# A change to a kernel

A Trainium2 kernel in Tile. Each change is traced through the code before it is run; then its result is given, and at the end why.

## The inputs

From the reference program:

~~~python
D_MODEL = 1024
BATCH = 1
SEQ = 512
DEPTH = 2
N_META = 16
CHUNK = 64
SUB = 16
RET_HEADS = 4
RET_DK = 128
RET_DV = 128
GLA_HEADS = 4
GLA_DK = 64
GLA_DV = 128
GLA_GATE_RANK = 16
GLA_TAU = 16.0
D_FF = 2816
CONV_W = 3
ROPE_BASE = 10000.0
EPS = 1e-6
RET_QK = RET_HEADS * RET_DK
RET_V = RET_HEADS * RET_DV
GLA_QK = GLA_HEADS * GLA_DK
GLA_V = GLA_HEADS * GLA_DV
D_MIX = RET_V + GLA_V
IN_SPLITS = (RET_QK, RET_QK, RET_V, RET_V, GLA_QK, GLA_QK, GLA_V, GLA_V, GLA_GATE_RANK)
IN_WIDTH = 2 * RET_QK + 2 * RET_V + 2 * GLA_QK + 2 * GLA_V + GLA_GATE_RANK
kernel_name = "hybrid_retention_gla_convffn"
_drawn_inputs = setup_inputs
def setup_inputs(seed: int = 0) -> dict:
    key = jax.random.key(seed)
    ks = jax.random.split(key, 18)
    nrm = lambda k, shape, s: jax.random.normal(k, shape, jnp.float32) * s
    gain = lambda k, shape: 1.0 + 0.02 * jax.random.normal(k, shape, jnp.float32)
    return {
        "x": nrm(ks[0], (BATCH, SEQ, D_MODEL), 1.0),
        "meta_tokens": nrm(ks[1], (N_META, D_MODEL), 1.0),
        "pre_mix_norm": gain(ks[2], (DEPTH, D_MODEL)),
        "w_in": nrm(ks[3], (DEPTH, D_MODEL, IN_WIDTH), D_MODEL ** -0.5),
        "gla_gate_w2": nrm(ks[4], (DEPTH, GLA_GATE_RANK, GLA_QK), GLA_GATE_RANK ** -0.5),
        "gla_gate_b": nrm(ks[5], (DEPTH, GLA_QK), 0.1),
        "ret_norm_w": gain(ks[6], (DEPTH, RET_V)),
        "gla_norm_w": gain(ks[7], (DEPTH, GLA_V)),
        "w_out": nrm(ks[8], (DEPTH, D_MIX, D_MODEL), D_MIX ** -0.5),
        "post_mix_norm": gain(ks[9], (DEPTH, D_MODEL)),
        "pre_ffn_norm": gain(ks[10], (DEPTH, D_MODEL)),
        "ffn_up": nrm(ks[11], (DEPTH, D_MODEL, 2 * D_FF), D_MODEL ** -0.5),
        "ffn_conv_w": nrm(ks[12], (DEPTH, CONV_W, 2 * D_FF), CONV_W ** -0.5),
        "ffn_conv_b": nrm(ks[13], (DEPTH, 2 * D_FF), 0.02),
        "ffn_down": nrm(ks[14], (DEPTH, D_FF, D_MODEL), D_FF ** -0.5),
        "post_ffn_norm": gain(ks[15], (DEPTH, D_MODEL)),
    }
def setup_inputs(seed=0):
    import zlib
    import numpy as np
    out = dict(_drawn_inputs(seed))
    spreads = {}
    factors = {'ret_norm_w': 2.885, 'gla_norm_w': 3.08, 'post_ffn_norm': 2.822}
    for name, (base, spread) in spreads.items():
        noise = np.random.default_rng([zlib.crc32(name.encode()), seed]).standard_normal(out[name].shape)
        drawn = base * np.exp(spread * noise) if base else spread * noise
        out[name] = __import__('jax').numpy.asarray(drawn.astype(out[name].dtype))
    for name, factor in factors.items():
        out[name] = (out[name] * factor).astype(out[name].dtype)
    return out
~~~

## The kernel

This version passes the check below. Parts that the changes do not touch are left out, as marked.

~~~python
import math
from contextlib import ExitStack
import concourse.bass as bass
import concourse.tile as tile
from concourse import mybir
from concourse._compat import with_exitstack
F16 = mybir.dt.float16
F32 = mybir.dt.float32
U8 = mybir.dt.uint8
AF = mybir.ActivationFunctionType
ALU = mybir.AluOpType
P = 128
NMETA = 16
SEQ = 512
L = NMETA + SEQ
D = 1024
KD = D // P
DEPTH = 2
INW = 3600
DFF = 2816
KF = DFF // P
NH = 4
EPS = 1e-6
TAU = 16.0
ROPE_BASE = 10000.0
CHUNKS = [(0, 128), (128, 128), (256, 128), (384, 128), (512, 16)]
HALF = 256
SPLIT = 232
WN = max(272, L - SPLIT)
LEVELS = [1, 2, 4, 8, 16, 32, 64]
SX = 8.0
SW = 128.0
SA = 8.0
IXW = 1.0 / (SX * SW)
IW = 1.0 / SW
TICK = 2
STAGES = 4
UNITS = 10
SLOTS = 41
AHEAD = 10
LEAD = 7
ULEAD = 5
MIX = (3, 7)
WARM = 20
IAW = 1.0 / (SA * SW)
C_RQ, C_RK, C_RV, C_RG, C_GQ, C_GK, C_GV, C_GR, C_GA = 0, 512, 1024, 1536, 2048, 2304, 2560, 3072, 3584
R_PRE, R_POST, R_PREF, R_POSTF, R_RET, R_GLA, R_GB = 0, 16, 32, 48, 64, 72, 80
NROW = 84
TILES = [("ga", 0)] + [(nm, h) for nm, n in (("gk", 2), ("gq", 2), ("gv", 4)) for h in range(n)]
TILES += [(nm, 2 * i + j) for i in range(2) for nm in ("rk", "rq", "rv") for j in range(2)]
TILES += [(nm, h) for nm in ("gr", "rg") for h in range(4)]
KPARTS = ((0, 8), (8, 8), (16, 6))
class Block:
    def __init__(self, kern, src, nk, c0, w):
        self.kern, self.src, self.nk, self.c0, self.w = kern, src, nk, c0, w
        self.unit = self.st = None
    def load(self):
        st = self.st = self.kern.stage.tile([P, self.nk, self.w], F32, tag="stage", name="st")
        self.kern.nc.sync.dma_start(st, self.src[:, self.c0 : self.c0 + self.w].rearrange("(k p) c -> p k c", p=P))
    def fetch(self):
        if self.unit is not None:
            return
        nc = self.kern.nc
        if self.st is None:
            self.load()
        st = self.st
        if self.w < 64:
            self.unit = self.kern.wpool.tile([P, self.nk, 2, self.w], F16, tag="unit", name="unit")
            u = self.unit.rearrange("p k i c -> p i k c")
        else:
            u = self.unit = self.kern.wpool.tile([P, 2, self.nk, self.w], F16, tag="unit", name="unit")
        nc.scalar.activation(u[:, 0], st, AF.Copy, scale=SW)
        nc.vector.scalar_tensor_tensor(out=u[:, 1], in0=st, scalar=SW, in1=u[:, 0], op0=ALU.mult, op1=ALU.subtract)
class Kern:
    def __init__(self, ctx, tc, a):
        self.tc, self.nc, self.a = tc, tc.nc, a
        nc = self.nc
        pool = lambda name, bufs, **kw: ctx.enter_context(tc.tile_pool(name=name, bufs=bufs, **kw))
        self.const = pool("const", 1)
        self.stage = pool("stage", STAGES)
        self.wpool = pool("wpool", UNITS)
        self.gen = pool("gen", SLOTS)
        self.small = pool("small", 4)
        self.pmm = pool("pmm", 3, space=bass.MemoryType.PSUM)
        self.pmx = pool("pmx", 5, space=bass.MemoryType.PSUM)
        self.bg = []
        self.rate = 1
    def spawn(self, gen):
        self.bg.append(gen)
    def tick(self, n=1):
        for _ in range(n):
            i = 0
            while i < len(self.bg):
                try:
                    if next(self.bg[i]) is None:
                        break
                    i += 1
                except StopIteration:
                    self.bg.pop(i)
    def finish(self, gen):
        if gen in self.bg:
            self.bg.remove(gen)
        for _ in gen:
            pass
    def drain(self):
        while self.bg:
            self.tick(TICK)
    def g(self, shape, dt=F32, name="g"):
        return self.gen.tile(shape, dt, tag="g", name=name)
    def sm(self, shape, name, dt=F32, bufs=None):
        return self.small.tile(shape, dt, tag=name, name=name, **({"bufs": bufs} if bufs else {}))
    def mm(self, shape, name="mm"):
        return self.pmm.tile(shape, F32, tag="mm", name=name)
    def mx(self, shape, name="mx"):
        return self.pmx.tile(shape, F32, tag="mx", name=name)
    def constants(self):
        nc, a, c = self.nc, self.a, self.const
        self.ident = c.tile([P, P], F32, name="ident")
        self.ones = c.tile([P, P], F32, name="ones")
        self.mhalf = c.tile([P, 8], F32, name="mhalf")
        self.par = c.tile([P, NROW], F32, name="par")
        self.pars = c.tile([P, 48], F32, name="pars")
        self.cvec = c.tile([P, 4 * 88], F32, name="cvec")
        nc.gpsimd.memset(self.ones, 1.0)
        nc.gpsimd.memset(self.mhalf, -0.5)
        nc.sync.dma_start(self.ident, a["c_ident"])
    def first_gains(self, r0):
        nc = self.nc
        pt = self.mx([P, 16], "ptc")
        nc.tensor.transpose(pt, r0[:16, :], self.ident[:16, :16])
        nc.vector.tensor_copy(self.par[:, 0:16], pt)
        nc.vector.tensor_scalar(out=self.pars[:, 0:16], in0=pt, scalar1=SX, scalar2=None, op0=ALU.mult)
    def gains(self):
        nc, a = self.nc, self.a
        rows = [self.g([P, P], F32, "rows") for i in range(5)]
        for nm, off in (("post_mix_norm", R_POST), ("pre_ffn_norm", R_PREF), ("post_ffn_norm", R_POSTF),
                        ("ret_norm_w", R_RET), ("gla_norm_w", R_GLA), ("gla_gate_b", R_GB)):
            n = 2 * a[nm].shape[1] // P
# ... lines 139 to 144 left out
        pt = self.mx([P, 512], "ptc")
# ... lines 146 to 153 left out
    def mixer_constants(self):
        nc, a, c = self.nc, self.a, self.const
        self.mask = c.tile([P, len(LEVELS), 64], U8, name="mask")
        mf = self.g([P, len(LEVELS), 64], F32, "maskf")
        nc.sync.dma_start(mf, a["c_mask"].rearrange("p (l c) -> p l c", l=len(LEVELS)))
        nc.gpsimd.tensor_copy(out=self.mask, in_=mf)
        self.decay = c.tile([P, 2, NH, 5], F32, name="decay")
        nc.sync.dma_start(self.decay, a["c_decay"])
        yield
    def tables(self):
        nc, a = self.nc, self.a
        self.cosT = self.g([P, L], F32, "cosT")
        self.sinT = self.g([P, L], F32, "sinT")
        self.tri = self.g([P, P], F32, "tri")
        nc.sync.dma_start(self.cosT, a["c_cos"])
        nc.sync.dma_start(self.sinT, a["c_sin"])
        nc.sync.dma_start(self.tri, a["c_tri"])
        yield
    def rstd(self, ss, n, scale, eps, w=P):
        nc = self.nc
        t = self.sm([P, 8], "rs_t")
        r = self.sm([P, 8], "rs_r")
        if not isinstance(eps, float):
            nc.vector.tensor_tensor(out=t[:w, :n], in0=ss, in1=eps, op=ALU.add)
        else:
            nc.vector.tensor_scalar(out=t[:w, :n], in0=ss, scalar1=scale, scalar2=eps, op0=ALU.mult, op1=ALU.add)
        nc.gpsimd.tensor_tensor(out=r[:w, :n], in0=t[:w, :n], in1=self.mhalf[:w, :n], op=ALU.pow)
        return r
    def split(self, dst, src, n0, n1):
        self.nc.scalar.activation(dst[:, 0, n0:n1], src, AF.Copy)
        self.nc.vector.tensor_tensor(out=dst[:, 1, n0:n1], in0=src, in1=dst[:, 0, n0:n1], op=ALU.subtract)
    def token_rstd(self, acc, n0, n1, out):
        nc = self.nc
        n = n1 - n0
        nk = next(i for i in range(1, 9) if n % i == 0 and n // i <= P)
        w = n // nk
        st = self.mx([P, 8], "nst")
        for i in range(nk):
            nc.tensor.matmul(st[:w, i : i + 1], acc[:, i * w : (i + 1) * w], self.ones[:, :1], start=True, stop=True)
        r = self.rstd(st[:w, :nk], nk, 1.0 / D, EPS, w)
# ... lines 194 to 199 left out
        out.append(bc)
    def sumsq(self, acc, k, src, n, last):
        nc = self.nc
        if k == 0:
            nc.scalar.activation(acc[:, :n], src, AF.Square)
        else:
            sq = self.sm([P, WN], "sq", bufs=3)
            nc.scalar.activation(sq[:, :n], src, AF.Square)
            eng = nc.vector if last else nc.gpsimd
            eng.tensor_tensor(out=acc[:, :n], in0=acc[:, :n], in1=sq[:, :n], op=ALU.add)
    def norms(self, m, acc, xh, n0, n1, rpost, rpre):
        nc = self.nc
        n = n1 - n0
# ... lines 213 to 233 left out
    def product(self, ps, units, rhs, n0, n1):
        nc = self.nc
        n = n1 - n0
        tot = len(units)
        for i, ((w, kk), x) in enumerate(zip(units, rhs)):
            nc.tensor.matmul(ps[:, :n], w[:, 0, kk, :], x[:, 0, n0:n1], start=i == 0, stop=False)
            nc.tensor.matmul(ps[:, :n], w[:, 0, kk, :], x[:, 1, n0:n1], start=False, stop=False)
            nc.tensor.matmul(ps[:, :n], w[:, 1, kk, :], x[:, 0, n0:n1], start=False, stop=i == tot - 1)
            if i % 8 == 7 and i + 1 < tot:
                self.tick(self.rate)
    def load_x(self):
        nc, a = self.nc, self.a
        self.xh = [self.g([P, 2, L], F16, "xh") for _ in range(KD)]
        self.h = self.const.tile([P, KD, L], F32, name="h")
        self.ss = self.const.tile([P, 10], F32, name="ss")
        nc.vector.memset(self.ss, 1.0)
        self.xs = []
        for t, (c0, w) in enumerate(CHUNKS):
            xt = [self.g([P, 512], F32, "xt") for _ in range(2)]
            for i in range(2):
                sl = slice(512 * i, 512 * (i + 1))
                if t == 0:
                    nc.sync.dma_start(xt[i][:NMETA, :], a["meta_tokens"][:, sl])
                    nc.sync.dma_start(xt[i][NMETA:, :], a["x"][0, : P - NMETA, sl])
                else:
                    nc.sync.dma_start(xt[i][:w, :], a["x"][0, c0 - NMETA : c0 - NMETA + w, sl])
            self.xs.append(xt)
            if t == 1:
                rows = self.g([P, P], F32, "rows")
                nc.sync.dma_start(rows[:16, :], a["pre_mix_norm"].rearrange("l (t p) -> (l t) p", p=P))
                for j in range(2):
                    self.blocks[j].load()
        for j in range(2, 4):
            self.blocks[j].load()
        return rows
    def start(self):
        nc = self.nc
        rows = self.load_x()
        first = self.const.tile([P, 8], F32, name="first")
        nc.scalar.activation(first, self.mhalf, AF.Square)
        wu = self.mx([P, P], "warm")
        for _ in range(WARM):
            nc.tensor.matmul(wu, self.ones, self.ones, start=True, stop=True)
        ys = [[self.g([P, 512], F32, "yt") for _ in range(2)] for _ in range(2)]
        for t in range(2):
            self.squares(t, ys[t])
        r = [self.row_rstd(t) for t in range(2)]
        self.first_gains(rows)
        self.blocks[0].fetch()
        for t in range(2):
            nc.scalar.activation(ys[t][0], self.xs[t][0], AF.Copy, scale=r[t][:, 0:1])
            nc.vector.tensor_scalar(out=ys[t][1], in0=self.xs[t][1], scalar1=r[t][:, 0:1], scalar2=None, op0=ALU.mult)
        self.blocks[1].fetch()
        for k in range(KD):
            self.first_part(k, ys, 0, 2, 0, HALF)
            if k in MIX:
                self.blocks[2 + MIX.index(k)].fetch()
    def squares(self, t, y):
        nc = self.nc
        w = CHUNKS[t][1]
        for i in range(2):
            x, acc = self.xs[t][i][:w], self.ss[:w, 2 * t + i : 2 * t + i + 1]
            if i:
                nc.vector.scalar_tensor_tensor(out=y[i][:w], in0=x, scalar=1.0, in1=x, op0=ALU.mult, op1=ALU.mult, accum_out=acc)
            else:
                nc.scalar.activation(y[i][:w], x, AF.Square, accum_out=acc)
    def row_rstd(self, t):
        s = self.sm([P, 1], "sst")
        self.nc.vector.tensor_tensor(out=s, in0=self.ss[:, 2 * t : 2 * t + 1], in1=self.ss[:, 2 * t + 1 : 2 * t + 2], op=ALU.add)
        return self.rstd(s, 1, 1.0 / D, EPS)
    def first_part(self, k, ys, t0, t1, n0, n1):
        nc = self.nc
        n = n1 - n0
        pt = self.mx([P, WN], "ptx")
        for t in range(t0, t1):
            c0, w = CHUNKS[t]
            nc.tensor.transpose(pt[:, c0 - n0 : c0 - n0 + w], ys[t - t0][k // 4][:w, k % 4 * P : (k % 4 + 1) * P], self.ident[:w, :w])
        gain = self.pars[:, R_PRE + k : R_PRE + k + 1]
        nc.scalar.activation(self.xh[k][:, 0, n0:n1], pt[:, :n], AF.Copy, scale=gain)
        nc.vector.scalar_tensor_tensor(out=self.xh[k][:, 1, n0:n1], in0=pt[:, :n], scalar=gain,
                                       in1=self.xh[k][:, 0, n0:n1], op0=ALU.mult, op1=ALU.subtract)
    def first_xh(self, t0, t1, n0, n1):
        nc = self.nc
        ys = []
# ... lines 318 to 330 left out
    def raw_h(self):
        nc = self.nc
        for t0, t1, n0, n1 in [(0, 2, 0, HALF), (2, 5, HALF, L)]:
            for k in range(KD):
                if k % 4 == 0:
                    yield
                pt = self.mx([P, WN], "pth")
                for t in range(t0, t1):
                    c0, w = CHUNKS[t]
                    nc.tensor.transpose(pt[:, c0 - n0 : c0 - n0 + w], self.xs[t][k // 4][:w, k % 4 * P : (k % 4 + 1) * P], self.ident[:w, :w])
                nc.scalar.activation(self.h[:, k, n0:n1], pt[:, : n1 - n0], AF.Copy)
    def plan(self):
        a = self.a
        self.blocks, self.key = [], {}
        def add(key, *args):
            self.key[key] = len(self.blocks)
            self.blocks.append(Block(self, *args))
# ... lines 348 to 364 left out
    def block(self, *key, ahead=AHEAD):
        i = self.key[key]
        for j in range(i, min(len(self.blocks), i + ahead)):
            self.blocks[j].fetch()
        return self.blocks[i].unit
    def project(self, u, evac, half, base=0):
        n0, n1 = ((base, SPLIT), (SPLIT, L))[half]
        ps = self.mm([P, WN], "pj")
        self.product(ps, [(u, k) for k in range(KD)], self.xh, n0, n1)
        evac(ps[:, : n1 - n0], n0, n1)
    def project_rank(self, u, out, half):
        nc = self.nc
        n0, n1 = ((0, SPLIT), (SPLIT, L))[half]
        ps = self.mm([P, WN], "pj")
        n = n1 - n0
        for k in range(KD):
            nc.tensor.matmul(ps[:32, :n], u[:, k, :, :], self.xh[k][:, 0, n0:n1], start=k == 0, stop=False)
            nc.tensor.matmul(ps[:16, :n], u[:, k, 0, :], self.xh[k][:, 1, n0:n1], start=False, stop=k == KD - 1)
        nc.scalar.activation(out[:, n0:n1], ps[:32, :n], AF.Copy, scale=IXW)
    def vt_evac(self, vt):
        return lambda ps, n0, n1: self.nc.scalar.activation(vt[:, n0:n1], ps, AF.Copy, scale=IXW)
    def v_natural(self, vt, ret):
        nc = self.nc
        vn = self.g([P, 4, P], F32, "vn")
        vnt = self.sm([16, P], "vnt", bufs=6)
        pt = self.mx([P, 4, P], "ptv")
        pt2 = self.mx([P, P], "ptv2")
        for j in range(4):
            nc.tensor.transpose(pt[:, j, :], vt[:, j * P : (j + 1) * P], self.ident)
        nc.tensor.transpose(pt2[:16, :], vt[:, 512:528], self.ident)
        if ret is None:
            nc.scalar.activation(vn, pt, AF.Copy)
            nc.scalar.activation(vnt, pt2[:16, :], AF.Copy)
        else:
            up = self.decay[:, 0, ret, :]
            for j in range(4):
                nc.scalar.activation(vn[:, j, :], pt[:, j, :], AF.Copy, scale=up[:, j : j + 1])
            nc.scalar.activation(vnt, pt2[:16, :], AF.Copy, scale=up[:16, 4:5])
        return lambda j: vn[:, j, :] if j < 4 else vnt
    def k_natural(self, kT):
        nc = self.nc
        kn = self.g([P, 4, P], F32, "kn")
        pt = self.mx([P, 4, P], "ptk")
        for j in range(4):
            nc.tensor.transpose(pt[:, j, :], kT[:, j * P : (j + 1) * P], self.ident)
        nc.scalar.activation(kn, pt, AF.Copy)
        return kn
    def head_out(self, intra, qT, sn, vn, wcol, gate, slot, hd):
        nc = self.nc
        ret = hd is not None
        o = self.mx([P, 4, P], "o")
        o2 = self.mx([P, P], "o2")
        for i in range(5):
            c0, wi = CHUNKS[i]
            dst = o[:, i, :] if i < 4 else o2[:wi, :]
            nc.tensor.matmul(dst, intra(i), vn(i), start=True, stop=i == 0)
            if i:
                nc.tensor.matmul(dst, qT[:, c0 : c0 + wi], sn[:, i - 1, :], start=False, stop=True)
        yield
        mv = self.sm([P, 5, 2], "mv")
        nc.gpsimd.memset(mv[:, 4, :], 1.0)
        for i in range(5):
            wi = CHUNKS[i][1]
            src = o[:, i, :] if i < 4 else o2[:wi, :]
            st = self.sm([P, 6], "bst", bufs=8)
            nc.vector.bn_stats(out=st[:wi], in_=src)
            nc.vector.bn_aggr(out=mv[:wi, i, :], in_=st[:wi])
        if ret:
            r = self.rstd(mv[:, :, 1], 5, 1.0, self.decay[:, 1, hd, :])
        else:
            q = self.sm([P, 5], "ms")
            nc.vector.tensor_tensor(out=q, in0=mv[:, :, 0], in1=mv[:, :, 0], op=ALU.mult)
            nc.vector.tensor_tensor(out=q, in0=q, in1=mv[:, :, 1], op=ALU.add)
            r = self.rstd(q, 5, 1.0, EPS * 64.0)
        yield
        on = self.g([P, 4, P], F32, "on")
        ont = self.sm([16, P], "ont", bufs=8)
        onv = lambda i: on[:, i, :] if i < 4 else ont
        for i in range(5):
            wi = CHUNKS[i][1]
            src = o[:, i, :] if i < 4 else o2[:wi, :]
            if ret:
                nc.vector.tensor_scalar(out=onv(i), in0=src, scalar1=mv[:wi, i, 0:1], scalar2=r[:wi, i : i + 1],
                                        op0=ALU.subtract, op1=ALU.mult)
            else:
                nc.vector.tensor_scalar(out=onv(i), in0=src, scalar1=r[:wi, i : i + 1], scalar2=None, op0=ALU.mult)
        while gate[0] is None:
            yield "waits"
        merged = self.merged[slot] = self.g([P, 2, L], F16, "merged")
        for t0, t1, n0, n1 in [(0, 2, 0, HALF), (2, 5, HALF, L)]:
            yield
            pt = self.mx([P, WN], "pto")
            for t in range(t0, t1):
                c0, w = CHUNKS[t]
                nc.tensor.transpose(pt[:, c0 - n0 : c0 - n0 + w], onv(t), self.ident[:w, :w])
            t = self.sm([P, WN], "tmp")
            n = n1 - n0
            nc.vector.scalar_tensor_tensor(out=t[:, :n], in0=pt[:, :n], scalar=self.par[:, wcol : wcol + 1], in1=gate[0][:, n0:n1],
                                           op0=ALU.mult, op1=ALU.mult)
            self.split(merged, t[:, :n], n0, n1)
    def rope(self, ps, dst, n0, n1):
        nc = self.nc
        n = n1 - n0
        b = self.sm([P, WN], "tmp")
        nc.vector.tensor_tensor(out=dst[:, n0:n1], in0=ps, in1=self.cosT[:, n0:n1], op=ALU.mult)
        nc.scalar.activation(b[0:64, :n], ps[64:128], AF.Copy)
        nc.scalar.activation(b[64:128, :n], ps[0:64], AF.Copy)
        nc.vector.tensor_tensor(out=b[:, :n], in0=b[:, :n], in1=self.sinT[:, n0:n1], op=ALU.mult)
        nc.gpsimd.tensor_tensor(out=dst[:, n0:n1], in0=dst[:, n0:n1], in1=b[:, :n], op=ALU.add)
    def ret_scores(self, kT, qT, res):
        nc = self.nc
        dg = self.g([P, 4, P], F32, "dgr")
        dt = self.sm([16, 16], "dgrt", bufs=4)
        ps, pst = self.mx([P, 4, P], "rs"), self.mx([P, 16], "rst")
        for c in range(4):
            nc.tensor.matmul(ps[:, c, :], kT[:, c * P : (c + 1) * P], qT[:, c * P : (c + 1) * P], start=True, stop=True)
        nc.tensor.matmul(pst[:16, :], kT[:, 512:528], qT[:, 512:528], start=True, stop=True)
        nc.vector.tensor_tensor(out=dg, in0=ps, in1=self.tri[:, None, :].to_broadcast([P, 4, P]), op=ALU.mult)
        nc.vector.tensor_tensor(out=dt, in0=pst[:16, :], in1=self.tri[:16, :16], op=ALU.mult)
        yield
        res["kn"] = self.k_natural(kT)
        res["in"] = lambda i: dg[:, i, :] if i < 4 else dt
        yield
    def ret_states(self, kn, vn, res):
        nc = self.nc
        sn = res["sn"] = self.g([P, 4, P], F32, "sn")
        ps = self.mx([P, P], "kv")
        for c in range(4):
            nc.tensor.matmul(ps, kn[:, c, :], vn(c), start=c == 0, stop=True, skip_group_check=c > 0)
            nc.scalar.activation(sn[:, c, :], ps, AF.Copy)
            if c % 2:
                yield
    def gla_states(self, kn, tot, vn, res):
        nc = self.nc
        sn = res["sn"] = self.g([P, 4, P], F32, "sn")
        ps = self.mx([P, 4, P], "kv")
        for c in range(4):
            for h in range(2):
                hs = slice(64 * h, 64 * h + 64)
                nc.tensor.matmul(ps[hs, c, :], kn[:, c, hs], vn[h](c), start=True, stop=True)
        nc.scalar.activation(sn[:, 0, :], ps[:, 0, :], AF.Copy)
        yield
        for c in range(1, 4):
            nc.vector.scalar_tensor_tensor(out=sn[:, c, :], in0=sn[:, c - 1, :], scalar=tot[:, c : c + 1], in1=ps[:, c, :], op0=ALU.mult, op1=ALU.add)
        yield
    def gla_decay(self, l, gaT, pr, res):
        nc = self.nc
        col = R_GB + 2 * l + pr
        bias = self.par[:, col : col + 1]
        nb = self.g([P, L], F32, "nl")
        e = self.g([P, L], F32, "ne")
        for n0, n1 in ((0, SPLIT), (SPLIT, L)):
            z = self.mx([P, WN], "z")
            zz = z[:, : n1 - n0]
            nc.tensor.matmul(zz, self.w2[:, pr * P : (pr + 1) * P], gaT[:, n0:n1], start=True, stop=True)
            nc.scalar.activation(e[:, n0:n1], zz, AF.Abs, bias=bias)
            nc.vector.tensor_scalar(out=nb[:, n0:n1], in0=zz, scalar1=bias, scalar2=0.0, op0=ALU.add, op1=ALU.min)
        yield
        nc.scalar.activation(e, e, AF.Exp, scale=-1.0)
        nc.scalar.activation(e, e, AF.Ln, bias=1.0)
        nc.vector.tensor_tensor(out=nb, in0=nb, in1=e, op=ALU.subtract)
        yield
        a = res["a"] = self.g([P, L], F32, "a")
        nc.scalar.activation(a, nb, AF.Exp, scale=0.25 / TAU)
        nc.scalar.activation(a, a, AF.Square)
        nc.scalar.activation(a, a, AF.Square)
        yield
    def level_scores(self, li, x, dg, dt):
        nc = self.nc
        lv = LEVELS[li]
        v = lambda t: t.rearrange("p (b two l) -> p b two l", two=2, l=lv)
        pbs = [self.mx([P, 512], "lps") for _ in range(2)]
        for c in range(5 if lv <= 8 else 4):
            c0, w = CHUNKS[c]
# ... lines 539 to 544 left out
        for h in range(2):
            pb = pbs[h]
            ps, pst = pb[:, :256].rearrange("p (c t) -> p c t", c=4), pb[:16, 256:264]
            if lv == 64:
                nc.vector.copy_predicated(dg[h][:, :, 64:128], self.mask[:, li, None, :].to_broadcast([P, 4, 64]), ps)
            else:
                o4 = dg[h].rearrange("p c (b two l) -> p c b two l", two=2, l=lv)[:, :, :, 1, :]
                m4 = self.mask[:, li, None, :].rearrange("p o (b l) -> p o b l", l=lv).to_broadcast([P, 4, 64 // lv, lv])
                nc.vector.copy_predicated(o4, m4, ps.rearrange("p c (b l) -> p c b l", l=lv))
            if lv <= 8:
                o4 = dt[:, h].rearrange("p (b two l) -> p b two l", two=2, l=lv)[:, :, 1, :]
                m4 = self.mask[:16, li, :8].rearrange("p (b l) -> p b l", l=lv)
                nc.vector.copy_predicated(o4, m4, pst.rearrange("p (b l) -> p b l", l=lv))
    def gla_scores(self, kq, a, res):
        nc = self.nc
        kT, qT = kq[:, 0, :], kq[:, 1, :]
        dg = [self.g([P, 4, P], F32, "dg") for _ in range(2)]
        dt = self.sm([16, 2, 16], "dgt", bufs=2)
        idb = self.ident[:, None, :].to_broadcast([P, 4, P])
        for h in range(2):
            hs = slice(64 * h, 64 * h + 64)
            ps = self.mx([P, 4, P], "d0")
            for c in range(4):
                nc.tensor.matmul(ps[:, c, :], kT[hs, c * P : (c + 1) * P], qT[hs, c * P : (c + 1) * P], start=True, stop=True)
            nc.vector.tensor_tensor(out=dg[h], in0=ps, in1=idb, op=ALU.mult)
            ptl = self.mx([P, 16], "ptl")
            nc.tensor.matmul(ptl[:16, :], kT[hs, 512:528], qT[hs, 512:528], start=True, stop=True)
            nc.vector.tensor_tensor(out=dt[:, h], in0=ptl[:16], in1=self.ident[:16, :16], op=ALU.mult)
        yield
        nc.vector.tensor_tensor(out=qT, in0=qT, in1=a, op=ALU.mult)
        tots = self.g([P, L], F32, "tots")
        tot, toff = a, 0
        xs = {}
        for step in range(len(LEVELS) + 1):
            if step < len(LEVELS):
                lv = LEVELS[step]
                n = L if lv <= 8 else 512
                nb = n // (2 * lv)
                v = lambda t: t.rearrange("p (b two l) -> p b two l", two=2, l=lv)
                x = xs[step] = self.g([P, 2, n], F16, "lvx")
                k0 = v(kT[:, :n])
                p0, b0, t0, l0 = [list(d) for d in k0.ap]
                both = bass.AP(tensor=k0.tensor, offset=k0.offset, ap=[p0, b0, [L + lv, 2], l0])
                nc.scalar.activation(v(x[:, 0]), both, AF.Copy)
                nc.vector.tensor_tensor(out=v(x[:, 1]), in0=both, in1=v(x[:, 0]), op=ALU.subtract)
                t2 = tot[:, : n // lv].rearrange("p (b two) -> p b two", two=2)
                nc.gpsimd.tensor_tensor(out=k0[:, :, 0, :], in0=k0[:, :, 0, :], in1=t2[:, :, 1:2].to_broadcast([P, nb, lv]), op=ALU.mult)
                q1 = v(qT[:, :n])[:, :, 1, :]
                nc.vector.tensor_tensor(out=q1, in0=q1, in1=t2[:, :, 0:1].to_broadcast([P, nb, lv]), op=ALU.mult)
                tn = tots[:, toff : toff + nb]
                toff += nb
                nc.vector.tensor_tensor(out=tn, in0=t2[:, :, 0], in1=t2[:, :, 1], op=ALU.mult)
                tot = tn
            if step > 0:
                self.level_scores(step - 1, xs.pop(step - 1), dg, dt)
            yield
        res["kn"], res["tot"] = self.k_natural(kT), tot
        res["in"] = [lambda i: dg[0][:, i, :] if i < 4 else dt[:, 0, :], lambda i: dg[1][:, i, :] if i < 4 else dt[:, 1, :]]
        yield
    def mixer(self, l):
        nc = self.nc
        self.merged = [None] * KD
        gaT = self.g([32, L], F32, "gaT")
        self.w2 = self.g([32, 256], F32, "w2")
        for i in range(2):
            nc.sync.dma_start(self.w2[16 * i : 16 * (i + 1), :], self.a["gla_gate_w2"][l])
        out, vnat, gates = {}, {}, {("gr", h): [None] for h in range(4)} | {("rg", h): [None] for h in range(4)}
        def evac(nm, h):
            def f(ps, n0, n1):
                if (nm, h) not in out:
                    out[nm, h] = self.g([P, L], F32, nm)
                    if base and nm in ("rq", "gr", "rg"):
                        nc.gpsimd.memset(out[nm, h][:, :base], 0.0)
                t = out[nm, h]
                if nm in ("rk", "rq"):
                    self.rope(ps, t, n0, n1)
                else:
                    nc.scalar.activation(t[:, n0:n1], ps, AF.Silu if nm in gates_n else AF.Copy, scale=IXW)
            return f
        base = 0 if l < DEPTH - 1 else 14
        gates_n = ("gr", "rg")
        kq = [self.gen.tile([P, 2, L], F32, tag="kq", name="kq", bufs=2) for _ in range(2)]
        for pr in range(2):
            out["gk", pr], out["gq", pr] = kq[pr][:, 0, :], kq[pr][:, 1, :]
            if base:
                nc.gpsimd.memset(kq[pr][:, 1, :base], 0.0)
        def gla(pr):
            res = {}
            yield from self.gla_decay(l, gaT, pr, res)
            yield from self.gla_scores(kq[pr], res["a"], res)
            heads = (2 * pr, 2 * pr + 1)
            while any(("gv", hd) not in vnat for hd in heads):
                yield "waits"
            yield from self.gla_states(res["kn"], res["tot"], [vnat["gv", hd] for hd in heads], res)
            for h, hd in enumerate(heads):
                hs = slice(64 * h, 64 * h + 64)
                yield from self.head_out(res["in"][h], kq[pr][hs, 1, :], res["sn"][hs], vnat["gv", hd], R_GLA + 4 * l + hd, gates["gr", hd], 4 + hd, None)
        def ret(hd):
            res = {}
            yield from self.ret_scores(out["rk", hd], out["rq", hd], res)
            while ("rv", hd) not in vnat:
                yield "waits"
            yield from self.ret_states(res["kn"], vnat["rv", hd], res)
            yield from self.head_out(res["in"], out["rq", hd], res["sn"], vnat["rv", hd], R_RET + 4 * l + hd, gates["rg", hd], hd, hd)
        def vtr(key):
            yield
            vnat[key] = self.v_natural(out[key], key[1] if key[0] == "rv" else None)
            yield
        def done(nm, h):
            if (nm, h) == ("gq", 1):
                self.spawn(gla(0))
                self.spawn(gla(1))
            elif nm in ("gv", "rv"):
                self.bg.insert(0, vtr((nm, h)))
            elif nm == "rq":
                self.spawn(ret(h))
            elif nm in gates_n:
                gates[nm, h][0] = out[nm, h]
        self.spawn(self.tables())
        self.rate = TICK
        seq = [(t, 0) for t in TILES[:LEAD]] + [(t, 1) for t in TILES[:LEAD]] + [(t, hf) for t in TILES[LEAD:] for hf in range(2)]
        for i, ((nm, h), half) in enumerate(seq):
            if i == LEAD:
                self.finish(self.later)
            if nm == "ga":
                self.project_rank(self.block(l, nm, h), gaT, half)
            else:
                self.project(self.block(l, nm, h), evac(nm, h), half, base if nm in ("rq", "gq", "gr", "rg") else 0)
# ... lines 673 to 677 left out
    def halves(self, l):
        return ((0 if l < DEPTH - 1 else 14, SPLIT), (SPLIT, L))
# ... lines 680 to 682 left out
        xh = [self.g([P, 2, L], F16, "xh") for _ in range(KD)]
        order = [4, 5, 6, 7, 0, 1, 2, 3]
        gens = []
        for n0, n1 in self.halves(l):
# ... lines 687 to 697 left out
        self.xh, self.later = xh, gens[1]
    def ffn_up(self, l):
# ... lines 700 to 703 left out
        us = {}
        def conv(u, c, col):
            ci = lambda i: 88 + (l * 3 + i) * 44 + col
            nc.scalar.activation(c[:, lo:L], u[:, 2 + lo : 2 + L], AF.Identity, scale=self.cvec[:, ci(2) : ci(2) + 1],
                                 bias=self.cvec[:, l * 44 + col : l * 44 + col + 1])
            for i in (1, 0):
                nc.vector.scalar_tensor_tensor(out=c[:, lo:L], in0=u[:, i + lo : i + L], scalar=self.cvec[:, ci(i) : ci(i) + 1],
                                               in1=c[:, lo:L], op0=ALU.mult, op1=ALU.add)
# ... lines 712 to 724 left out
        pend = []
        def finish(col):
            ca = self.g([P, L], F32, "ca")
            cg = self.g([P, L], F32, "cg")
            conv(us.pop(("upa", col)), ca, col)
            nc.scalar.activation(ca[:, lo:], ca[:, lo:], AF.Gelu_apprx_tanh)
            conv(us.pop(("upg", col)), cg, KF + col)
            flush()
            pend.append((ca, cg))
        def flush():
            while pend:
                ca, cg = pend.pop()
                nc.vector.scalar_tensor_tensor(out=cg[:, lo:], in0=ca[:, lo:], scalar=SA, in1=cg[:, lo:], op0=ALU.mult, op1=ALU.mult)
                t = self.g([P, 2, L], F16, "ffa")
                self.split(t, cg[:, lo:], lo, L)
                av.append(t)
# ... lines 741 to 758 left out
        xh = [self.g([P, 2, L], F16, "xh") for _ in range(KD)]
# ... lines 760 to 778 left out
        self.xh, self.later = xh, gens[1]
# ... lines 780 to 805 left out
        def final(t):
            s = self.sm([P, 1], "sst")
            nc.vector.tensor_tensor(out=s, in0=ss[:, 2 * t : 2 * t + 1], in1=ss[:, 2 * t + 1 : 2 * t + 2], op=ALU.add)
            r = self.rstd(s, 1, 1.0 / D, EPS)
            for i in range(2):
                nc.vector.scalar_tensor_tensor(out=ys[t][i], in0=ys[t][i], scalar=r[:, 0:1], in1=hps[t][i], op0=ALU.mult, op1=ALU.add)
                nc.sync.dma_start(self.a["out"][0, P * t : P * (t + 1), 512 * i : 512 * (i + 1)], ys[t][i])
        hps = {}
        def residual(t):
            c0 = NMETA + P * t
            hps[t] = []
            for i in range(2):
                hp = self.mx([P, 4, P], "hp")
                for k in range(4):
                    nc.tensor.transpose(hp[:, k, :], self.h[:, 4 * i + k, c0 : c0 + P], self.ident)
                hps[t].append(hp.rearrange("p a b -> p (a b)"))
                yield
# ... lines 823 to 847 left out
@with_exitstack
def hybrid_trunk(ctx: ExitStack, tc: tile.TileContext, a):
    Kern(ctx, tc, a).run()
_INS = ["x", "meta_tokens", "pre_mix_norm", "w_in", "gla_gate_w2", "gla_gate_b", "ret_norm_w", "gla_norm_w", "w_out",
# ... lines 852 to 872 left out
def kernel(**inputs):
# ... lines 874 to 878 left out
    src = {n: np.ascontiguousarray(inputs[n]) for n in _INS}
    src.update(_constants())
    for n, v in src.items():
        arrays[f"in_{n}"] = v
        a[n] = nc.dram_tensor(f"in_{n}", v.shape, mybir.dt.from_np(v.dtype), kind="ExternalInput").ap()
    a["out"] = nc.dram_tensor("out_0", (1, SEQ, D), F32, kind="ExternalOutput").ap()
# ... lines 885 to 889 left out
~~~

## The check

Each version is built for the chip and then run in the instruction-level simulator with its race detector on. The run must end, and the outputs must be finite and agree with the reference within bounds. A version can fail by a data race, a semaphore race, a deadlock, NaN or inf, wrong values, a read of memory that it has not written, or a refusal by the build. The simulator fills memory that was never written with NaN and refuses most reads of bytes that still belong to an earlier tile. Tile gives a tile its slot at its first write; tiles of one tag take their slots in the order in which the code first writes them, while other ready work may be reordered; a deadlock over slots is found when the kernel is built.

## Change 1, to the kernel above

~~~diff
--- before.py
+++ after.py
@@ -65,12 +65,14 @@
             self.load()
         st = self.st
         if self.w < 64:
-            self.unit = self.kern.wpool.tile([P, self.nk, 2, self.w], F16, tag="unit", name="unit")
-            u = self.unit.rearrange("p k i c -> p i k c")
+            self.unit = self.kern.wpool.tile([P, self.nk, 2, 2, self.w], F16, tag="unit", name="unit")
+            us = [self.unit[:, :, j].rearrange("p k i c -> p i k c") for j in range(2)]
         else:
-            u = self.unit = self.kern.wpool.tile([P, 2, self.nk, self.w], F16, tag="unit", name="unit")
-        nc.scalar.activation(u[:, 0], st, AF.Copy, scale=SW)
-        nc.vector.scalar_tensor_tensor(out=u[:, 1], in0=st, scalar=SW, in1=u[:, 0], op0=ALU.mult, op1=ALU.subtract)
+            self.unit = self.kern.wpool.tile([P, 2, self.nk, self.w], F16, tag="unit", name="unit")
+            us = [self.unit]
+        for u in us:
+            nc.scalar.activation(u[:, 0], st, AF.Copy, scale=SW)
+            nc.vector.scalar_tensor_tensor(out=u[:, 1], in0=st, scalar=SW, in1=u[:, 0], op0=ALU.mult, op1=ALU.subtract)
 class Kern:
     def __init__(self, ctx, tc, a):
         self.tc, self.nc, self.a = tc, tc.nc, a
@@ -117,7 +119,7 @@
         nc, a, c = self.nc, self.a, self.const
         self.ident = c.tile([P, P], F32, name="ident")
         self.ones = c.tile([P, P], F32, name="ones")
-        self.mhalf = c.tile([P, 8], F32, name="mhalf")
+        self.mhalf = c.tile([P, 10], F32, name="mhalf")
         self.par = c.tile([P, NROW], F32, name="par")
         self.pars = c.tile([P, 48], F32, name="pars")
         self.cvec = c.tile([P, 4 * 88], F32, name="cvec")
@@ -171,8 +173,8 @@
         yield
     def rstd(self, ss, n, scale, eps, w=P):
         nc = self.nc
-        t = self.sm([P, 8], "rs_t")
-        r = self.sm([P, 8], "rs_r")
+        t = self.sm([P, 10], "rs_t")
+        r = self.sm([P, 10], "rs_r")
         if not isinstance(eps, float):
             nc.vector.tensor_tensor(out=t[:w, :n], in0=ss, in1=eps, op=ALU.add)
         else:
@@ -269,7 +271,7 @@
     def start(self):
         nc = self.nc
         rows = self.load_x()
-        first = self.const.tile([P, 8], F32, name="first")
+        first = self.const.tile([P, 10], F32, name="first")
         nc.scalar.activation(first, self.mhalf, AF.Square)
         wu = self.mx([P, P], "warm")
         for _ in range(WARM):
@@ -378,9 +380,9 @@
         ps = self.mm([P, WN], "pj")
         n = n1 - n0
         for k in range(KD):
-            nc.tensor.matmul(ps[:32, :n], u[:, k, :, :], self.xh[k][:, 0, n0:n1], start=k == 0, stop=False)
-            nc.tensor.matmul(ps[:16, :n], u[:, k, 0, :], self.xh[k][:, 1, n0:n1], start=False, stop=k == KD - 1)
-        nc.scalar.activation(out[:, n0:n1], ps[:32, :n], AF.Copy, scale=IXW)
+            for i in range(2):
+                nc.tensor.matmul(ps[:64, :n], u[:, k].rearrange("p j i c -> p (j i c)"), self.xh[k][:, i, n0:n1], start=k + i == 0, stop=k + i == KD)
+        nc.scalar.activation(out[:, n0:n1], ps[:64, :n], AF.Copy, scale=IXW)
     def vt_evac(self, vt):
         return lambda ps, n0, n1: self.nc.scalar.activation(vt[:, n0:n1], ps, AF.Copy, scale=IXW)
     def v_natural(self, vt, ret):
@@ -409,59 +411,67 @@
             nc.tensor.transpose(pt[:, j, :], kT[:, j * P : (j + 1) * P], self.ident)
         nc.scalar.activation(kn, pt, AF.Copy)
         return kn
-    def head_out(self, intra, qT, sn, vn, wcol, gate, slot, hd):
-        nc = self.nc
-        ret = hd is not None
-        o = self.mx([P, 4, P], "o")
-        o2 = self.mx([P, P], "o2")
-        for i in range(5):
+    def head_out(self, heads):
+        nc = self.nc
+        n = len(heads)
+        os = [self.mx([P, 4, P], "o") for _ in heads]
+        o2s = [self.mx([P, P], "o2") for _ in heads]
+        for (intra, _, _, vn, *_), o in zip(heads, os):
+            for i in range(4):
+                nc.tensor.matmul(o[:, i, :], intra(i), vn(i), start=i == 0, stop=i == 0, skip_group_check=i > 0)
+        for i in range(1, 5):
             c0, wi = CHUNKS[i]
-            dst = o[:, i, :] if i < 4 else o2[:wi, :]
-            nc.tensor.matmul(dst, intra(i), vn(i), start=True, stop=i == 0)
-            if i:
-                nc.tensor.matmul(dst, qT[:, c0 : c0 + wi], sn[:, i - 1, :], start=False, stop=True)
-        yield
-        mv = self.sm([P, 5, 2], "mv")
-        nc.gpsimd.memset(mv[:, 4, :], 1.0)
-        for i in range(5):
-            wi = CHUNKS[i][1]
-            src = o[:, i, :] if i < 4 else o2[:wi, :]
-            st = self.sm([P, 6], "bst", bufs=8)
-            nc.vector.bn_stats(out=st[:wi], in_=src)
-            nc.vector.bn_aggr(out=mv[:wi, i, :], in_=st[:wi])
+            for (_, qT, sn, *_), o, o2 in zip(heads, os, o2s):
+                dst = o[:, i, :] if i < 4 else o2[:wi]
+                nc.tensor.matmul(dst, qT[:, c0 : c0 + wi], sn[:, i - 1, :], start=i == 4, stop=i < 4, skip_group_check=i < 4)
+        for (intra, _, _, vn, *_), o2 in zip(heads, o2s):
+            nc.tensor.matmul(o2[:16], intra(4), vn(4), start=False, stop=True)
+        src = lambda h, i: os[h][:, i, :] if i < 4 else o2s[h][:16]
+        yield
+        mv = self.sm([P, n, 5, 2], "mv")
+        nc.gpsimd.memset(mv[:, :, 4, :], 1.0)
+        for h in range(n):
+            for i in range(5):
+                wi = CHUNKS[i][1]
+                st = self.sm([P, 6], "bst", bufs=8)
+                nc.vector.bn_stats(out=st[:wi], in_=src(h, i))
+                nc.vector.bn_aggr(out=mv[:wi, h, i, :], in_=st[:wi])
+        ret = heads[0][-1] is not None
         if ret:
-            r = self.rstd(mv[:, :, 1], 5, 1.0, self.decay[:, 1, hd, :])
+            r = self.rstd(mv[:, 0, :, 1], 5, 1.0, self.decay[:, 1, heads[0][-1], :])
         else:
-            q = self.sm([P, 5], "ms")
-            nc.vector.tensor_tensor(out=q, in0=mv[:, :, 0], in1=mv[:, :, 0], op=ALU.mult)
-            nc.vector.tensor_tensor(out=q, in0=q, in1=mv[:, :, 1], op=ALU.add)
-            r = self.rstd(q, 5, 1.0, EPS * 64.0)
-        yield
-        on = self.g([P, 4, P], F32, "on")
-        ont = self.sm([16, P], "ont", bufs=8)
-        onv = lambda i: on[:, i, :] if i < 4 else ont
-        for i in range(5):
-            wi = CHUNKS[i][1]
-            src = o[:, i, :] if i < 4 else o2[:wi, :]
-            if ret:
-                nc.vector.tensor_scalar(out=onv(i), in0=src, scalar1=mv[:wi, i, 0:1], scalar2=r[:wi, i : i + 1],
-                                        op0=ALU.subtract, op1=ALU.mult)
-            else:
-                nc.vector.tensor_scalar(out=onv(i), in0=src, scalar1=r[:wi, i : i + 1], scalar2=None, op0=ALU.mult)
-        while gate[0] is None:
-            yield "waits"
-        merged = self.merged[slot] = self.g([P, 2, L], F16, "merged")
-        for t0, t1, n0, n1 in [(0, 2, 0, HALF), (2, 5, HALF, L)]:
-            yield
-            pt = self.mx([P, WN], "pto")
-            for t in range(t0, t1):
-                c0, w = CHUNKS[t]
-                nc.tensor.transpose(pt[:, c0 - n0 : c0 - n0 + w], onv(t), self.ident[:w, :w])
-            t = self.sm([P, WN], "tmp")
-            n = n1 - n0
-            nc.vector.scalar_tensor_tensor(out=t[:, :n], in0=pt[:, :n], scalar=self.par[:, wcol : wcol + 1], in1=gate[0][:, n0:n1],
-                                           op0=ALU.mult, op1=ALU.mult)
-            self.split(merged, t[:, :n], n0, n1)
+            q = self.sm([P, n, 5], "ms")
+            nc.vector.tensor_tensor(out=q, in0=mv[:, :, :, 0], in1=mv[:, :, :, 0], op=ALU.mult)
+            nc.vector.tensor_tensor(out=q, in0=q, in1=mv[:, :, :, 1], op=ALU.add)
+            r = self.rstd(q.rearrange("p h i -> p (h i)"), 5 * n, 1.0, EPS * 64.0)
+        yield
+        onvs = []
+        for h in range(n):
+            on, ont = self.g([P, 4, P], F32, "on"), self.sm([16, P], "ont", bufs=8)
+            onvs.append((on, ont))
+            for i in range(5):
+                wi = CHUNKS[i][1]
+                to = on[:, i, :] if i < 4 else ont
+                rr = r[:wi, 5 * h + i : 5 * h + i + 1]
+                if ret:
+                    nc.vector.tensor_scalar(out=to, in0=src(h, i), scalar1=mv[:wi, h, i, 0:1], scalar2=rr, op0=ALU.subtract, op1=ALU.mult)
+                else:
+                    nc.vector.tensor_scalar(out=to, in0=src(h, i), scalar1=rr, scalar2=None, op0=ALU.mult)
+        for (on, ont), (*_, wcol, gate, slot, _) in zip(onvs, heads):
+            while gate[0] is None:
+                yield "waits"
+            merged = self.merged[slot] = self.g([P, 2, L], F16, "merged")
+            for t0, t1, n0, n1 in [(0, 2, 0, HALF), (2, 5, HALF, L)]:
+                yield
+                pt = self.mx([P, WN], "pto")
+                for t in range(t0, t1):
+                    c0, w = CHUNKS[t]
+                    nc.tensor.transpose(pt[:, c0 - n0 : c0 - n0 + w], on[:, t, :] if t < 4 else ont, self.ident[:w, :w])
+                t = self.sm([P, WN], "tmp")
+                w = n1 - n0
+                nc.vector.scalar_tensor_tensor(out=t[:, :w], in0=pt[:, :w], scalar=self.par[:, wcol : wcol + 1], in1=gate[0][:, n0:n1],
+                                               op0=ALU.mult, op1=ALU.mult)
+                self.split(merged, t[:, :w], n0, n1)
     def rope(self, ps, dst, n0, n1):
         nc = self.nc
         n = n1 - n0
@@ -507,18 +517,22 @@
         for c in range(1, 4):
             nc.vector.scalar_tensor_tensor(out=sn[:, c, :], in0=sn[:, c - 1, :], scalar=tot[:, c : c + 1], in1=ps[:, c, :], op0=ALU.mult, op1=ALU.add)
         yield
-    def gla_decay(self, l, gaT, pr, res):
-        nc = self.nc
-        col = R_GB + 2 * l + pr
-        bias = self.par[:, col : col + 1]
-        nb = self.g([P, L], F32, "nl")
-        e = self.g([P, L], F32, "ne")
+    def gate_logits(self, l, gaT):
+        nc = self.nc
+        nbs, es = [[self.g([P, L], F32, nm) for _ in range(2)] for nm in ("nl", "ne")]
         for n0, n1 in ((0, SPLIT), (SPLIT, L)):
-            z = self.mx([P, WN], "z")
-            zz = z[:, : n1 - n0]
-            nc.tensor.matmul(zz, self.w2[:, pr * P : (pr + 1) * P], gaT[:, n0:n1], start=True, stop=True)
-            nc.scalar.activation(e[:, n0:n1], zz, AF.Abs, bias=bias)
-            nc.vector.tensor_scalar(out=nb[:, n0:n1], in0=zz, scalar1=bias, scalar2=0.0, op0=ALU.add, op1=ALU.min)
+            zs = [self.mx([P, WN], "z") for _ in range(2)]
+            for pr in range(2):
+                rows = slice(32 * pr, 32 * pr + 32)
+                nc.tensor.matmul(zs[pr][:, : n1 - n0], self.w2[rows, pr * P : (pr + 1) * P], gaT[rows, n0:n1], start=True, stop=True)
+            for pr in range(2):
+                col = R_GB + 2 * l + pr
+                bias, zz = self.par[:, col : col + 1], zs[pr][:, : n1 - n0]
+                nc.scalar.activation(es[pr][:, n0:n1], zz, AF.Abs, bias=bias)
+                nc.vector.tensor_scalar(out=nbs[pr][:, n0:n1], in0=zz, scalar1=bias, scalar2=0.0, op0=ALU.add, op1=ALU.min)
+        return list(zip(nbs, es))
+    def gla_decay(self, nb, e, res):
+        nc = self.nc
         yield
         nc.scalar.activation(e, e, AF.Exp, scale=-1.0)
         nc.scalar.activation(e, e, AF.Ln, bias=1.0)
@@ -561,15 +575,15 @@
         dg = [self.g([P, 4, P], F32, "dg") for _ in range(2)]
         dt = self.sm([16, 2, 16], "dgt", bufs=2)
         idb = self.ident[:, None, :].to_broadcast([P, 4, P])
+        pss, ptl = [self.mx([P, 4, P], "d0") for _ in range(2)], [self.mx([P, 16], "ptl") for _ in range(2)]
+        for c, (c0, w) in enumerate(CHUNKS):
+            for h in range(2):
+                hs = slice(64 * h, 64 * h + 64)
+                dst = pss[h][:, c, :] if c < 4 else ptl[h][:16]
+                nc.tensor.matmul(dst, kT[hs, c0 : c0 + w], qT[hs, c0 : c0 + w], start=True, stop=True)
         for h in range(2):
-            hs = slice(64 * h, 64 * h + 64)
-            ps = self.mx([P, 4, P], "d0")
-            for c in range(4):
-                nc.tensor.matmul(ps[:, c, :], kT[hs, c * P : (c + 1) * P], qT[hs, c * P : (c + 1) * P], start=True, stop=True)
-            nc.vector.tensor_tensor(out=dg[h], in0=ps, in1=idb, op=ALU.mult)
-            ptl = self.mx([P, 16], "ptl")
-            nc.tensor.matmul(ptl[:16, :], kT[hs, 512:528], qT[hs, 512:528], start=True, stop=True)
-            nc.vector.tensor_tensor(out=dt[:, h], in0=ptl[:16], in1=self.ident[:16, :16], op=ALU.mult)
+            nc.vector.tensor_tensor(out=dg[h], in0=pss[h], in1=idb, op=ALU.mult)
+            nc.vector.tensor_tensor(out=dt[:, h], in0=ptl[h][:16], in1=self.ident[:16, :16], op=ALU.mult)
         yield
         nc.vector.tensor_tensor(out=qT, in0=qT, in1=a, op=ALU.mult)
         tots = self.g([P, L], F32, "tots")
@@ -604,10 +618,11 @@
     def mixer(self, l):
         nc = self.nc
         self.merged = [None] * KD
-        gaT = self.g([32, L], F32, "gaT")
-        self.w2 = self.g([32, 256], F32, "w2")
-        for i in range(2):
+        gaT = self.g([64, L], F32, "gaT")
+        self.w2 = self.g([64, 256], F32, "w2")
+        for i in range(4):
             nc.sync.dma_start(self.w2[16 * i : 16 * (i + 1), :], self.a["gla_gate_w2"][l])
+        logits = []
         out, vnat, gates = {}, {}, {("gr", h): [None] for h in range(4)} | {("rg", h): [None] for h in range(4)}
         def evac(nm, h):
             def f(ps, n0, n1):
@@ -630,28 +645,28 @@
                 nc.gpsimd.memset(kq[pr][:, 1, :base], 0.0)
         def gla(pr):
             res = {}
-            yield from self.gla_decay(l, gaT, pr, res)
+            yield from self.gla_decay(*logits[pr], res)
             yield from self.gla_scores(kq[pr], res["a"], res)
             heads = (2 * pr, 2 * pr + 1)
             while any(("gv", hd) not in vnat for hd in heads):
                 yield "waits"
             yield from self.gla_states(res["kn"], res["tot"], [vnat["gv", hd] for hd in heads], res)
-            for h, hd in enumerate(heads):
-                hs = slice(64 * h, 64 * h + 64)
-                yield from self.head_out(res["in"][h], kq[pr][hs, 1, :], res["sn"][hs], vnat["gv", hd], R_GLA + 4 * l + hd, gates["gr", hd], 4 + hd, None)
+            yield from self.head_out([(res["in"][h], kq[pr][64 * h : 64 * h + 64, 1, :], res["sn"][64 * h : 64 * h + 64], vnat["gv", hd],
+                                       R_GLA + 4 * l + hd, gates["gr", hd], 4 + hd, None) for h, hd in enumerate(heads)])
         def ret(hd):
             res = {}
             yield from self.ret_scores(out["rk", hd], out["rq", hd], res)
             while ("rv", hd) not in vnat:
                 yield "waits"
             yield from self.ret_states(res["kn"], vnat["rv", hd], res)
-            yield from self.head_out(res["in"], out["rq", hd], res["sn"], vnat["rv", hd], R_RET + 4 * l + hd, gates["rg", hd], hd, hd)
+            yield from self.head_out([(res["in"], out["rq", hd], res["sn"], vnat["rv", hd], R_RET + 4 * l + hd, gates["rg", hd], hd, hd)])
         def vtr(key):
             yield
             vnat[key] = self.v_natural(out[key], key[1] if key[0] == "rv" else None)
             yield
         def done(nm, h):
             if (nm, h) == ("gq", 1):
+                logits.extend(self.gate_logits(l, gaT))
                 self.spawn(gla(0))
                 self.spawn(gla(1))
             elif nm in ("gv", "rv"):
~~~

### Trace

1. Hunks in order.
- `Block.fetch`: the narrow unit (w<64, the "ga" block) becomes [P,nk,2,2,w] f16, tag "unit", written twice.
- `mhalf`, `rs_t`, `rs_r`, `first`: 8 to 10 columns.
- `project_rank`: 64 output partitions of `ps` (tag "mm"), both halves of `xh`, new start/stop.
- `head_out`: takes a list of heads; n tiles `o`, n tiles `o2` (tag "mx", pool `pmx`, 5 bufs); new flags; `mv`, `q` gain a head axis.
- `gate_logits` split from `gla_decay`: 2 "z" tiles per half, 4 `gen` tiles.
- `gla_scores`: 2 "d0" and 2 "ptl" tiles, interleaved by head.
- `mixer`: `gaT`, `w2` 64 partitions, 4 DMAs; `logits`; new calls; `done` calls `gate_logits`.

2. `fetch`. j=0 and j=1 each get hi (`u[:, 0]`) and lo (`u[:, 1]`) from `st`, so all 64 columns per k are written. Size 8×64×2 = 1024 B, below a 128-wide unit of 8×2×128×2 = 4096 B. The widened small tiles: `nc.gpsimd.memset(self.mhalf, -0.5)` covers all 10 columns, and `rstd` slices `[:w, :n]` with n at most 10.

3. `project_rank` flags: `start=k + i == 0, stop=k + i == KD`, KD=8. (0,0): start. (0,1) to (7,0): sums 1..7, neither flag. (7,1): sum 8, stop. Is another pair at 0 or 8? k≤7 and i≤1 give 8 only at (7,1). Rows are (j i c): 0-15 hi, 16-31 lo, 32-47 hi, 48-63 lo. The lo rows now also collect lo·x_lo, a true term of the product. `(j i c)` is contiguous for fixed k. All 64 rows are written before the copy into `gaT`.

4. `gate_logits` values. `w2` rows 16i:16i+16 for i=0..3 each hold `gla_gate_w2[l]`. pr=0 contracts rows 0:32, pr=1 rows 32:64; lhsT and rhs both start at partition 32, a legal row position. Each sum is w2ᵀ(hi+lo). The two row tiles write `zs[0]` and `zs[1]`, separate live tiles and so separate banks; by the Trainium skill's page "PSUM — Partial Sum Buffer", different row tiles cannot access the same bank at the same time. Is `gaT` complete? TILES[:7] = ga, gk0, gk1, gq0, gq1, gv0, gv1; `seq` runs half 0 of all seven, then half 1 with ga at index 7 and gq1 at index 11. The call of `done` lies in the omitted mixer lines; `gla` read both halves of `gaT` after the same event. `logits.extend` precedes both spawns.

5. Is `par[:, R_GB...]` written before the moved read? The read moves from the first tick after the spawn to the spawn itself. `gains` and `run` are partly left out, so the position of that write cannot be fixed.

6. `gla_scores`. All matmuls are start and stop single groups on disjoint columns; a later start clears bits but not data. h=0 uses rows 0:64 into `pss[0]`/`ptl[0]`, h=1 rows 64:128 into `pss[1]`/`ptl[1]`: four distinct banks. Four of five "mx" slots, all read before the `yield`. Does a fifth-slot shortage arise? `tick` advances the first non-waiting generator; gla(0) is ahead of gla(1) and holds no PSUM tile across its yields before `gla_states`. `vtr` uses two tiles inside one step. Closed.

7. `head_out` accumulation on `o`, one head. i=0: start, clears the bits of the bank on all four quadrants (M=128), writes columns 0:128. i=1,2,3: no start; bits clear, so they overwrite and set bits, as the same PSUM page states for disjoint columns. Second loop i=1..3: `start=i == 4` false, bits set, qT·sn adds. i=4: start on `o2[:16]`, another bank, then `intra(4)` adds with stop. The sums match the old ones. `skip_group_check` is set on exactly the matmuls into regions with no open group of their own: i>0 in loop one, i<4 in loop two.

8. Row tiles within one bank. For GLA, `qT` and `sn` are 64-row slices; h=1 starts at partition 64. PE order: o0[0..3], o1[0..3] (K=128), then o0[1] (rows 0:64), o1[1] (rows 64:128), o0[2], o1[2], o0[3], o1[3], o2_0, o2_1, then `intra(4)` (K=16, rows 0:16) into o2_0, o2_1. In banks o0 and o1 the 64-row writes of one bank all use one row tile. The K=128 matmuls span every row. The suspect pair is o2_1: a write from rows 64:128, then one from rows 0:16, with one matmul between. The old code had this pair adjacent, in the opposite order, for h=1. The PSUM page measured collisions for row tiles "of one tiling mode"; these differ in mode (64 rows against at most 32), and the Trainium skill does not say what holds across modes. The pair stays a possible conflict, not a shown one.

9. "mx" slots in `head_out`, n=2: four tiles held across two yields until the `tensor_scalar` normalisation. What can be traced in those gaps? Main-loop `project` uses `pmm`, not `pmx`. `done` does `self.bg.insert(0, vtr(...))` for "gv"/"rv"; `v_natural` writes `pt` and `pt2`, two tiles. With four held, `pt` takes the fifth slot. `pt2` needs a slot: `pt` is released by `nc.scalar.activation(vn, pt, ...)`, which depends on the four transposes into `pt`. The transpose into `pt2` is traced before that copy but on PE, so `pt2` takes `pt`'s slot afterwards. No cycle. Also the release of `os` does not depend on `pt2`.

10. Two `head_out` at once (8 tiles)? `tick` breaks at the first generator yielding None. gla(1) runs only while gla(0) yields "waits". gla(0) waits before `gla_states` (no PSUM held) and at the gate, after normalisation has read `os` and `o2s`. If gv2, gv3 are ready whenever gla(1) proceeds, gv0, gv1 are too, so gla(0) is not overtaken and then resumed mid-way except through the gate: gla(1) holds four, gate "gr"0 arrives, gla(0) resumes and needs one "pto" at a time, each released by its own `scalar_tensor_tensor`. The fifth slot serves. `ret` generators sit behind both. A `ret` holding two while gla resumes on a gate: also one tile at a time.

11. SBUF slots. Tag "g", 41 slots: `nl`/`ne` of pair 1 now live from `done` until gla(1) runs, two more tiles; `on` has one more per GLA pair during gate waits. "ont": at most 4 GLA + 4 retention = 8 bufs, which fits. "mv": 4 bufs, released at normalisation at the latest. The peak on "g" depends on omitted lines and cannot be counted; removed blocks carry no explicit waits.

12. Indices. `r` column 5h+i matches `q.rearrange("p h i -> p (h i)")`. `mv[:, :, 4, :]` is preset to 1.0, so partitions 16:128 are defined. `heads[0][-1]` is `hd` or None. Tuples have 8 fields; `(*_, wcol, gate, slot, _)` takes the last four correctly. `w = n1 - n0` is assigned after the transpose loop and reassigned on the next trip.

13. Weighing. No fault certain on every schedule was found. Possible ones, ranked: a build-time deadlock on "g" or "mx" slots (steps 9-11), then a bank conflict on o2_1 (step 8). The riskiest new access is the start-less accumulation in `o`, closed by `start=i == 0` clearing the whole bank once. The forecast is a pass.

Verdict before the run: it passes the check (chance of passing: 62 in 100).

### Result

The version passed the check. It also gave the right result on a Trainium2 chip.

## Why change 1 passed

A near version failed with a data race:

~~~text
PsumBankConflict: PSUM bank conflict (core 0): PE WRITE(ptl_932) and the earlier PE WRITE(ptl_932) both use PSUM bank 3, partitions 0-31, and nothing orders them: the earlier instruction is PE instruction #817 and engine PE is only synchronized with PE instructions through #774. PSUM collision: two Tensor Engine matmuls from different row tiles (stationary operands at SBUF partitions 0 and 64, tiling mode 64x32) write the same PSUM bank quadrant (partitions 0-15 and 0-15) without ordering. The PE array runs different row tiles of one tiling mode concurrently; on trn2 this is NRT error 1004 (PSUM_COLLISION) at 4 or more fp32 columns per matmul and silently wrong sums at 1-2 columns.
[cut]
~~~

From that version to this one (the hunks that bear on the fault; one other is left out):

~~~diff
--- before.py
+++ after.py
@@ -576,13 +576,13 @@
         dt = self.sm([16, 2, 16], "dgt", bufs=2)
         idb = self.ident[:, None, :].to_broadcast([P, 4, P])
-        pss, ptl = [self.mx([P, 4, P], "d0") for _ in range(2)], self.mx([P, 2, 16], "ptl")
+        pss, ptl = [self.mx([P, 4, P], "d0") for _ in range(2)], [self.mx([P, 16], "ptl") for _ in range(2)]
         for c, (c0, w) in enumerate(CHUNKS):
             for h in range(2):
                 hs = slice(64 * h, 64 * h + 64)
-                dst = pss[h][:, c, :] if c < 4 else ptl[:16, h, :]
+                dst = pss[h][:, c, :] if c < 4 else ptl[h][:16]
                 nc.tensor.matmul(dst, kT[hs, c0 : c0 + w], qT[hs, c0 : c0 + w], start=True, stop=True)
         for h in range(2):
             nc.vector.tensor_tensor(out=dg[h], in0=pss[h], in1=idb, op=ALU.mult)
-        nc.vector.tensor_tensor(out=dt, in0=ptl[:16], in1=self.ident[:16, None, :16].to_broadcast([16, 2, 16]), op=ALU.mult)
+            nc.vector.tensor_tensor(out=dt[:, h], in0=ptl[h][:16], in1=self.ident[:16, :16], op=ALU.mult)
         yield
         nc.vector.tensor_tensor(out=qT, in0=qT, in1=a, op=ALU.mult)
~~~

The rule, stated in the message and in the Trainium skill's page "PSUM — Partial Sum Buffer", is that two TensorE matmuls from different row tiles of one tiling mode must not write the same bank and quadrant unordered.

The change interleaves the heads in `gla_scores`. At c=4, `kT[hs, c0 : c0 + w]` starts at partition 0 for h=0 and at partition 64 for h=1. Both matmuls are issued back to back and write partitions 0-15.

The near version put both heads in one tile, `self.mx([P, 2, 16], "ptl")`, with `dst = ptl[:16, h, :]`. The columns were disjoint but the bank was shared. The message names this pair: two PE writes to `ptl_932`, bank 3, stationary operands at partitions 0 and 64, mode 64x32. At 16 fp32 columns, the message and the page both give error 1004 on trn2 (not run on a chip).

This version writes `[self.mx([P, 16], "ptl") for _ in range(2)]` and `ptl[h][:16]`. These are two live tiles in two banks. The kernel before the change was protected the same way, by allocating `ptl` inside the `for h` loop. `pss` and `zs` also give each row tile its own tile, and so do `os` and `o2s` for the 64-row matmuls; `o2_1` also takes the `intra(4)` matmul from rows 0:16.

The trace in hindsight. Step 6 decided it: "four distinct banks" for `pss` and `ptl`. Step 13 named the start-less accumulation in `o` as riskiest, while the near version failed at `ptl`.

Step 10's "gla(1) runs only while gla(0) yields "waits"" is false: it also runs once `tick` has popped the finished gla(0), which then holds no PSUM.

The build settles the slot doubts of steps 9-11. The pair on `o2_1` from step 8 stands in this version; it was not flagged and the chip result was right.

Step 5's "from the first tick after the spawn" holds for pair 0 only: the read of pair 1 came when gla(1) first ran, which is later.

Steps 2 (nk=8), 4 (the `done` call), 5 and 11 rested on left-out lines.

To carry over. When a change interleaves or merges matmuls of one tiling mode whose stationary operands start at different partitions (0 and 64, or 0 and 32), check that no two row tiles write the same bank and quadrant unordered, for instance by giving each row tile its own PSUM tile. Disjoint columns of one tile that fits in one bank still share the bank and, on the same partitions, the quadrant.
